# A change to a kernel

A Trainium2 kernel in Tile for eight cores. Each change is traced through the code before it is run; then its result is given, and at the end why.

## The inputs

From the reference program:

~~~python
D_MODEL = 2048
BATCH = 1
SEQ = 256
DEPTH = 1
DEC_BATCH = 1
DEC_SEQ = 256
PAST_LEN = 128
HEAD_DIM = 128
NA_HEADS = 8
GQA_Q_HEADS = 8
GQA_KV_HEADS = 2
GRID_W = 64
NA_ROWS_MAX = 8
NA_COLS = 16
NA_QCOL_BLOCK = 16
NA_KCOL_BLOCK = NA_QCOL_BLOCK + NA_COLS
Q_BLOCK = 128
ROPE_THETA = 10000.0
PLE_DIM = 256
D_FF = -(-8 * D_MODEL // (3 * 256)) * 256
RMS_EPS = 1e-6
NEG_INF = -1e30
NA_WIDTH = NA_HEADS * HEAD_DIM
GQA_Q_WIDTH = GQA_Q_HEADS * HEAD_DIM
GQA_KV_WIDTH = GQA_KV_HEADS * HEAD_DIM
IN_COLS = 3 * NA_WIDTH + GQA_Q_WIDTH + 2 * GQA_KV_WIDTH + 2 * D_MODEL
kernel_name = "hybrid_natten_gqa_sandwich_encoder"
_drawn_inputs = setup_float32
def setup_float32(seed: int = 0) -> dict:
    key = jax.random.key(0)
    ks = jax.random.split(key, 24)
    f32 = jnp.float32
    def w(k, shape, fan_in):
        return jax.random.normal(k, shape, f32) * fan_in ** -0.5
    def gain(k, shape):
        return 1.0 + 0.1 * jax.random.normal(k, shape, f32)
    return {
        "x_prompt": jax.random.normal(ks[0], (BATCH, SEQ, D_MODEL), f32),
        "x_sample": jax.random.normal(ks[1], (DEC_BATCH, DEC_SEQ, D_MODEL), f32),
        "p_prompt": jax.random.normal(ks[2], (DEPTH, BATCH, SEQ, PLE_DIM), f32),
        "p_sample": jax.random.normal(ks[3], (DEPTH, DEC_BATCH, DEC_SEQ, PLE_DIM), f32),
        "g_pre_mix": gain(ks[4], (DEPTH, D_MODEL)),
        "w_in": w(ks[5], (DEPTH, D_MODEL, IN_COLS), D_MODEL),
        "rpb": 0.1 * jax.random.normal(ks[6], (DEPTH, NA_HEADS, 2 * NA_ROWS_MAX - 1, 2 * NA_COLS - 1), f32),
        "g_q": gain(ks[7], (DEPTH, HEAD_DIM)),
        "g_k": gain(ks[8], (DEPTH, HEAD_DIM)),
        "w_branch_a": w(ks[9], (DEPTH, NA_WIDTH, D_MODEL), NA_WIDTH),
        "w_branch_b": w(ks[10], (DEPTH, GQA_Q_WIDTH, D_MODEL), GQA_Q_WIDTH),
        "w_out": w(ks[11], (DEPTH, D_MODEL, D_MODEL), D_MODEL),
        "g_post_mix": gain(ks[12], (DEPTH, D_MODEL)),
        "g_pre_ffn": gain(ks[13], (DEPTH, D_MODEL)),
        "w_ffn_in": w(ks[14], (DEPTH, D_MODEL, 2 * D_FF), D_MODEL),
        "w_ffn_out": w(ks[15], (DEPTH, D_FF, D_MODEL), D_FF),
        "g_post_ffn": gain(ks[16], (DEPTH, D_MODEL)),
        "w_ple": w(ks[17], (DEPTH, PLE_DIM, D_MODEL), PLE_DIM),
        "w_ple_gate": w(ks[18], (DEPTH, D_MODEL, D_MODEL), D_MODEL),
        "g_ple": gain(ks[19], (DEPTH, D_MODEL)),
    }
def setup_float32(seed=0):
    import zlib
    import numpy as np
    out = dict(_drawn_inputs(seed))
    spreads = {}
    factors = {}
    for name, (base, spread) in spreads.items():
        noise = np.random.default_rng([zlib.crc32(name.encode()), seed]).standard_normal(out[name].shape)
        drawn = base * np.exp(spread * noise) if base else spread * noise
        out[name] = __import__('jax').numpy.asarray(drawn.astype(out[name].dtype))
    for name, factor in factors.items():
        out[name] = (out[name] * factor).astype(out[name].dtype)
    return out
def setup_inputs():
    return {k: jnp.asarray(v).astype(jnp.bfloat16) for k, v in setup_float32(0).items()}
~~~

## The kernel

This version passes the check below. Parts that the changes do not touch are left out, as marked.

~~~python
import math
from contextlib import ExitStack
import ml_dtypes
import numpy as np
from concourse import mybir
import concourse.bass as bass
A = mybir.AluOpType
F = mybir.ActivationFunctionType
AX = mybir.AxisListType
BF = mybir.dt.bfloat16
F32 = mybir.dt.float32
G = [list(range(8))]
D = 2048
# ... lines 14 to 21 left out
def rope_tables():
# ... lines 23 to 29 left out
    return np.concatenate(cos + sin, axis=1).astype(np.float32)
# ... lines 31 to 35 left out
def kernel(tc, ins, outs):
    nc = tc.nc
    pid = nc.partition_id()
    V, S, P, T = nc.vector, nc.scalar, nc.gpsimd, nc.tensor
# ... lines 40 to 42 left out
    c_big = nc.inline_tensor(np.concatenate([np.eye(128, dtype=np.float32), na_mask(), rt[0:128], rt[128:256]], axis=1),
# ... lines 44 to 46 left out
    with (
        tc.sbuf_pool(name="wp", bufs=1) as wp,
        tc.sbuf_pool(name="cp", bufs=1) as cp,
        tc.tile_pool(name="dr", bufs=1, space=bass.MemoryType.DRAM) as dr,
        tc.psum_pool(name="pmm", bufs=3) as pmm,
        tc.psum_pool(name="patt", bufs=2) as patt,
        tc.psum_pool(name="ptr", bufs=2) as ptr,
        tc.psum_pool(name="pst", bufs=1) as pst,
    ):
        es = ExitStack()
        tp = ep = es.enter_context(tc.sbuf_pool(name="ep", bufs=2))
        def mm():
            return pmm.tile([128, 2, 256], F32, name="mm")
        chain = []
        def wload(out, in_, depth=4, after=None):
            i = nc.sync.dma_start(out=out, in_=in_)
            if len(chain) >= depth:
                tc.add_manual_dep(i.ins, chain[-depth].ins.name, SYNC, reason="throttle")
            if after is not None:
                tc.add_manual_dep(i.ins, after.ins.name, SYNC, reason="throttle")
            chain.append(i)
# ... lines 68 to 70 left out
        S.dma_start(out=grow[0:16, :], in_=ins["g_pre_mix"][0].rearrange("(k p) -> k p", p=128))
        S.dma_start(out=grow[16:32, :], in_=ins["g_pre_ffn"][0].rearrange("(k p) -> k p", p=128))
        idf = cp.tile([128, 128], F32, name="idf")
        P.dma_start(out=idf[:], in_=c_idf[:, :])
        grow2 = cp.tile([4, 128], BF, name="grow2")
        P.dma_start(out=grow2[0:2, :], in_=ins["g_post_mix"][0].rearrange("(k p) -> k p", p=128))
        P.dma_start(out=grow2[2:4, :], in_=ins["g_post_ffn"][0].rearrange("(k p) -> k p", p=128))
        z = ep.tile([7, 128], BF, name="z", bufs=1)
        V.memset(z[:], 0.0)
        def bc_load(name, src, n):
            t = cp.tile([128, n], BF, name=name)
            a = src[0:1, :]
            P.dma_start(out=t[:], in_=bass.AP(a.tensor, a.offset, [[0, 128], [1, n]]))
            return t
        xin = (ins["x_prompt"][0], ins["x_sample"][0])
        xtok = []
        for s in range(2):
            xt_ = wp.tile([128, 2, D], BF, name=f"xtok{s}", tag="ag", bufs=3)
            xtok.append(xt_)
# ... lines 90 to 92 left out
        wi = ins["w_in"][0]
        def wsl(c0, n):
            return wi[:, bass.ds(c0, n)].rearrange("(k p) n -> p k n", p=128)
# ... lines 96 to 99 left out
        kvh = pid // 4
        quart = pid % 4
        xload(0)
        wload(wg[:, 0:8, 0:256], wsl(pid * 256 + 4608, 256)[:, 0:8, :])
        wload(wg[:, 8:16, 0:256], wsl(pid * 256 + 4608, 256)[:, 8:16, :])
# ... lines 105 to 107 left out
        wload(wqkv[:, :, 0:128], wsl(pid * 128, 128))
        wload(wqkv[:, :, 128:256], wsl(pid * 128 + 1024, 128))
        wload(wqkv[:, :, 256:384], wsl(pid * 128 + 2048, 128))
        wload(wqkv[:, :, 384:512], wsl(pid * 128 + 3072, 128))
        for k in range(0, 16, 8):
            wload(wg[:, k:k + 8, 256:512], wsl(pid * 256 + 6656, 256)[:, k:k + 8, :])
        wpl = wp.tile([128, 2, 256], BF, name="wpl")
        wload(wpl[:], ins["w_ple"][0].rearrange("(k p) n -> p k n", p=128))
        r1 = wp.tile([128, 32, 256], BF, name="r1", tag="r1")
        wba, wo = r1[:, 0:16, :], r1[:, 16:32, :]
        wload(wba[:, 0:8, :], ins["w_branch_a"][0].rearrange("(k p) n -> p k n", p=128))
        wload(wba[:, 8:16, :], ins["w_branch_b"][0].rearrange("(k p) n -> p k n", p=128))
        wor = ins["w_out"][0].rearrange("(k p) n -> p k n", p=128)
        for k in range(0, 16, 8):
            wload(wo[:, k:k + 8, :], wor[:, k:k + 8, :])
        wf = wp.tile([128, 16, 1408], BF, name="wf")
        wfi = ins["w_ffn_in"][0]
        wload(wf[:, :, 704:768], wfi[:, bass.ds(pid * 704 + 5632 + 640, 64)].rearrange("(k p) n -> p k n", p=128), 3)
        for k in range(0, 16, 2):
            for dst, c0, n in ((0, 0, 704), (768, 5632, 640)):
                wload(wf[:, k:k + 2, dst:dst + n],
                      wfi[k * 128:(k + 2) * 128, bass.ds(pid * 704 + c0, n)].rearrange("(k p) n -> p k n", p=128), 3)
        c2 = wp.tile([128, 16384], BF, name="c2", tag="c1")
        wpg = c2[:, 11264:15360].rearrange("p (k n) -> p k n", k=16)
        fB = c2[:, 0:11264].rearrange("p (k n) -> p k n", k=44)
        wpgr = ins["w_ple_gate"][0].rearrange("(k p) n -> p k n", p=128)
        for k in range(0, 16, 4):
            wload(wpg[:, k:k + 4, :], wpgr[:, k:k + 4, :], 2)
        wfo = wp.tile([128, 44, 256], BF, name="wfo", tag="r1")
        def wfo_load(after):
            wfov = ins["w_ffn_out"][0].rearrange("(r f) n -> r f n", f=704)
            for j in range(5):
                for h in range(2):
                    wload(wfo[:, j * 8 + 4 * h:j * 8 + 4 * h + 4, :],
                          wfov[4 * h:4 * h + 4, j * 128:(j + 1) * 128, :].rearrange("r p n -> p r n"), 2, after)
            wrest = wfov[:, 640:704, :].rearrange("(m two) p n -> two p m n", two=2)
            for h in range(2):
                wload(wfo[64 * h:64 * h + 64, 40:44, :], wrest[h], 2, after)
        P.dma_start(out=z[:, 48:79], in_=ins["rpb"][0].rearrange("h a b -> (h a) b")[bass.ds(pid * 15 + 4, 7), :])
        ropek = ep.tile([128, 1, 256], F32, name="ropek", bufs=1)
        P.dma_start(out=ropek[:, 0, :], in_=c_rope[bass.ds((pid % 2) * 128, 128), :])
        gk = bc_load("gk", ins["g_k"], 128)
        gq = bc_load("gq", ins["g_q"], 128)
        cb = ep.tile([128, 576], F32, name="cb", bufs=1)
# ... lines 152 to 155 left out
        P.dma_start(out=rep[:], in_=z[:].rearrange("p (o f) -> p o f", o=1).to_broadcast([7, 64, 128]))
        gple = bc_load("gple", ins["g_ple"], 256)
        ones = cp.tile([128, 1], BF, name="ones")
        V.memset(ones[:], 1.0)
        mh = cp.tile([128, 2], F32, name="mh")
        P.memset(mh[:], -0.5)
        gT = cp.tile([128, 36], F32, name="gT")
        gpm = cp.tile([128, 2], F32, name="gpm")
        pg = ptr.tile([128, 1024], BF, name="tr")
        T.transpose(pg[:, 0:32], grow[:], idb[0:32, 0:32])
        V.tensor_copy(gT[:, 0:32], pg[:, 0:32])
        def post_gains():
            pg = ptr.tile([128, 1024], BF, name="tr")
            T.transpose(pg[:, 0:4], grow2[:], idb[0:4, 0:4])
            V.tensor_copy(gT[:, 32:36], pg[:, 0:4])
            V.tensor_scalar(out=gpm[:], in0=gT[:, 32:34], scalar1=0.5, scalar2=None, op0=A.mult)
        def rstd(dst, ss, n, scale):
            m = tp.tile([128, 2], F32, name="rs_m")
            V.tensor_scalar(out=m[:, 0:n], in0=ss, scalar1=scale, scalar2=EPS, op0=A.mult, op1=A.add)
            return P.tensor_tensor(out=dst, in0=m[:, 0:n], in1=mh[:, 0:n], op=A.pow)
        def bcast(r, name, dt=F32):
            ps = pst.tile([128, 256], F32, name="st")
            for t in range(2):
                T.matmul(ps[:, t * 128:(t + 1) * 128], r[:, t:t + 1].to_broadcast([128, 128]), idf[:], start=True, stop=True)
            o = tp.tile([128, 256], dt, name=name)
            V.tensor_copy(o[:], ps[:])
            return o
        es2 = ExitStack()
        es2.enter_context(tc.manual_schedule(engines={mybir.EngineType.PE, mybir.EngineType.DVE, mybir.EngineType.Activation}))
        xT = wp.tile([128, 16, 512], BF, name="xT")
        rs0 = cp.tile([128, 4], F32, name="rs0")
        rb0 = [None, None]
        def x_sq(s):
            ss4 = tp.tile([128, 2, 2], F32, name="ss4")
            for t in range(2):
                for h in range(2):
                    junk = tp.tile([128, D // 2], BF, name="junk", bufs=1)
                    S.activation(out=junk[:], in_=xtok[s][:, t, h * 1024:(h + 1) * 1024], func=F.Square,
                                 accum_out=ss4[:, h, t:t + 1])
            return ss4
        def x_stage(s, ss4):
            for t in range(2):
                for h in range(2):
                    ps = ptr.tile([128, 8, 128], BF, name="tr")
                    for k in range(8):
                        kk = h * 8 + k
                        T.transpose(ps[:, k, :], xtok[s][:, t, kk * 128:(kk + 1) * 128], idb[:])
                    c = slice((2 * s + t) * 128, (2 * s + t + 1) * 128)
                    V.tensor_tensor(out=xgT[:, h * 8:h * 8 + 8, c], in0=ps[:],
                                    in1=gT[:, h * 8:h * 8 + 8].rearrange("p (k o) -> p k o", o=1).to_broadcast([128, 8, 128]),
                                    op=A.mult)
                    S.copy(xT[:, h * 8:h * 8 + 8, c], ps[:])
            ss = tp.tile([128, 2], F32, name="ssx")
            V.tensor_tensor(out=ss[:], in0=ss4[:, 0, :], in1=ss4[:, 1, :], op=A.add)
            return rstd(rs0[:, 2 * s:2 * s + 2], ss[:], 2, 1.0 / D)
        def rbc(s):
            o = ep.tile([128, 256], F32, name=f"rb0_{s}", bufs=1)
            ps = pst.tile([128, 256], F32, name="st")
            for t in range(2):
                T.matmul(ps[:, t * 128:(t + 1) * 128], rs0[:, 2 * s + t:2 * s + t + 1].to_broadcast([128, 128]), idf[:],
# ... lines 216 to 219 left out
        def b2(ap):
            return ap.rearrange("p (o f) -> p o f", o=1).to_broadcast([128, 2, 256])
        def gate_mm(ps, gi, s, c):
            for k in range(16):
                T.matmul(ps[:, c, :], wg[:, k, gi * 256 + c * 128:gi * 256 + (c + 1) * 128],
                         xgT[:, k, s * 256:(s + 1) * 256], start=(k == 0), stop=(k == 15))
        def gate_fin(ps, gi, s):
            t_ = tp.tile([128, 2, 256], BF, name="gtmp")
            V.tensor_tensor(out=t_[:], in0=ps[:], in1=b2(rb0[s][:]), op=A.mult)
            S.activation(out=tg[:, gi, :, s * 256:(s + 1) * 256], in_=t_[:], func=F.Tanh, scale=0.5)
        ss4 = x_sq(0)
        x_stage(0, ss4)
        ga0 = mm()
# ... lines 233 to 238 left out
        ga1 = mm()
# ... lines 240 to 244 left out
        def rope_tab(tab, g, n):
            C, Sn = tab[:, :, 0:128], tab[:, :, 128:256]
            gb = g[:].rearrange("p (o f) -> p o f", o=1).to_broadcast([128, n, 128])
            P.tensor_tensor(out=C, in0=C, in1=gb, op=A.mult)
            for t in range(n):
                sv = Sn[:, t, :].rearrange("p (a b c) -> p a b c", a=2, b=2)
                gv = g[:].rearrange("p (a b c) -> p a b c", a=2, b=2)
                for b in range(2):
                    P.tensor_tensor(out=sv[:, :, b, :], in0=sv[:, :, b, :], in1=gv[:, :, 1 - b, :], op=A.mult)
            return C, Sn
        def norm_rope(src, n, r, C, Sn, out):
            ss = tp.tile([128, 2], F32, name="ssq")
            jk = tp.tile([128, 128], BF, name="jk")
            for t in range(n):
                S.activation(out=jk[:], in_=src[:, t, :], func=F.Square, scale=r[:, t:t + 1], accum_out=ss[:, t:t + 1])
            t1 = tp.tile([128, 2, 128], F32, name="rt1", bufs=1)
            t2 = tp.tile([128, 2, 128], F32, name="rt2", bufs=1)
            V.tensor_tensor(out=t1[:, 0:n], in0=src, in1=C, op=A.mult)
            fac = tp.tile([128, 2], F32, name="fac")
            rstd(fac[:, 0:n], ss[:, 0:n], n, 1.0 / 128)
            for t in range(n):
# ... lines 266 to 268 left out
                for b in range(2):
                    V.tensor_tensor(out=ov[:, :, b, :], in0=iv[:, :, 1 - b, :], in1=sv[:, :, b, :], op=A.mult)
            V.tensor_tensor(out=t1[:, 0:n], in0=t1[:, 0:n], in1=t2[:, 0:n], op=A.add)
            V.tensor_tensor(out=fac[:, 0:n], in0=fac[:, 0:n], in1=r, op=A.mult)
            for t in range(n):
                V.tensor_scalar(out=out[:, t, :], in0=t1[:, t, :], scalar1=fac[:, t:t + 1], scalar2=None, op0=A.mult)
        Ck, Sk = rope_tab(ropek, gk, 1)
        Cq, Sq = rope_tab(rope, gq, 2)
        with tc.issue_after(pow_b.ins):
            bt = ep.tile([128, 2, 256], BF, name="bt", bufs=1)
            for h in range(2):
                for t in range(2):
                    src = bass.AP(rep.tensor, rep[:].offset + (3 - 2 * t - h) * 8192 + 63, [[127, 64], [8192, 4], [1, 64]])
                    P.dma_start(out=bt[64 * h:64 * h + 64, t, :].rearrange("p (a b) -> p a b", a=4), in_=src)
            ptok = ep.tile([128, 4, 256], BF, name="ptok", tag="junk", bufs=1)
            for s, n in enumerate(("p_prompt", "p_sample")):
                P.dma_start(out=ptok[:, 2 * s:2 * s + 2, :], in_=ins[n][0, 0].rearrange("(t p) f -> p t f", p=128))
        xsel = ep.tile([128, 16, 128], BF, name="xsel", tag="x4k", bufs=1)
        V.tensor_copy(xsel[:], xgT[:, :, bass.ds(quart * 128, 128)])
        rsel = ep.tile([128, 1], F32, name="rsel", bufs=1)
        V.tensor_copy(rsel[:], rs0[:, bass.ds(quart, 1)])
        pkv = mm()
        for k in range(16):
            T.matmul(pkv[:, 0, :], xsel[:, k, :], wqkv[:, k, 512:768], start=(k == 0), stop=(k == 15))
        kvp = ep.tile([128, 2, 128], BF, name="kvp", bufs=1)
        kn = ep.tile([128, 1, 128], BF, name="kn", bufs=1)
        S.mul(kvp[:, 1, :], pkv[:, 0, 128:256], rsel[:])
        norm_rope(pkv[:, 0:1, 0:128], 1, rsel[:], Ck, Sk, kn)
        qk = ep.tile([128, 2, 2, 256], BF, name="qk", bufs=1)
        def qk_proj(s):
            ps = mm()
            for i in range(2):
                for k in range(16):
                    T.matmul(ps[:, i, :], wqkv[:, k, i * 128:(i + 1) * 128], xgT[:, k, s * 256:(s + 1) * 256],
                             start=(k == 0), stop=(k == 15))
            V.tensor_tensor(out=qk[:, s, :, :], in0=ps[:], in1=b2(rb0[s][:]), op=A.mult)
        qk_proj(0)
        pk = ptr.tile([128, 1024], BF, name="tr")
        T.transpose(pk[:, 0:128], kn[:, 0, :], idb[:])
        V.tensor_copy(kvp[:, 0, :], pk[:, 0:128])
        kvall = ep.tile([128, 8, 2, 128], BF, name="kvall", tag="x4k", bufs=1)
        with tc.collective(replica_groups=G, shared_outs=[kvall[:]], sems=1, stream="K") as cc:
            inc = cc.remote_dma_broadcast_einops(kvall[:], kvp[:], remote_sem=cc.sems[0], repeat="R p a f -> S p R a f")
            cc.wait_inc(cc.sems[0], inc, acquire=[kvall[:]])
        kvs = ep.tile([128, 4, 2, 128], BF, name="kvs", bufs=1)
        va = ep.tile([128, 4, 128], BF, name="va", bufs=1)
        qn = ep.tile([128, 4, 128], BF, name="qn", bufs=1)
        qbT = ep.tile([128, 2, 256], BF, name="qbT", bufs=1)
        def vq(s):
            ps = mm()
            for t in range(2):
                tt = 2 * s + t
                for k in range(16):
                    T.matmul(ps[:, t, :], xgT[:, k, tt * 128:(tt + 1) * 128], wqkv[:, k, 256:512],
                             start=(k == 0), stop=(k == 15))
            return ps
        def vq_fin(ps, s):
            for t in range(2):
                S.mul(va[:, 2 * s + t, :], ps[:, t, 0:128], rs0[:, 2 * s + t:2 * s + t + 1])
            norm_rope(ps[:, :, 128:256], 2, rs0[:, 2 * s:2 * s + 2], Cq, Sq, qn[:, 2 * s:2 * s + 2, :])
        def qtr(s):
            pq = ptr.tile([128, 1024], BF, name="tr")
            for t in range(2):
                T.transpose(pq[:, t * 128:(t + 1) * 128], qn[:, 2 * s + t, :], idb[:])
            V.tensor_copy(qbT[:, s, :], pq[:, 0:256])
        biasm = ep.tile([128, 2, 256], F32, name="biasm", bufs=1)
        def scores(s, kind):
            ps = patt.tile([128, 2, 256], F32, name="att")
            for t in range(2):
                if kind == 0:
                    lhs, rhs = qk[:, s, 0, t * 128:(t + 1) * 128], qk[:, s, 1, :]
                else:
                    lhs, rhs = qbT[:, s, t * 128:(t + 1) * 128], kvs[:, 2 * s:2 * s + 2, 0, :]
                T.matmul(ps[:, t, :], lhs, rhs, start=True, stop=True)
            mx = tp.tile([128, 2], F32, name="mx")
            nm = tp.tile([128, 2], F32, name="nm")
            if kind == 0:
                sc = tp.tile([128, 2, 256], F32, name="f512")
                V.scalar_tensor_tensor(out=sc[:], in0=ps[:], scalar=SCALE, in1=biasm[:], op0=A.mult, op1=A.add)
# ... lines 348 to 350 left out
            V.reduce_max(mx[:], src[:], axis=AX.X)
            V.tensor_scalar(out=nm[:], in0=mx[:], scalar1=-es_, scalar2=None, op0=A.mult)
            pe = tp.tile([128, 2, 256], BF, name="pe")
            sm = tp.tile([128, 2], F32, name="sm")
            for t in range(2):
                S.activation(out=pe[:, t, :], in_=src[:, t, :], func=F.Exp, bias=nm[:, t:t + 1], scale=es_,
                             accum_out=sm[:, t:t + 1])
            return pe, sm
        def norm_p(st):
            pe, sm = st
            V.reciprocal(sm[:], sm[:])
            for t in range(2):
                V.tensor_scalar(out=pe[:, t, :], in0=pe[:, t, :], scalar1=sm[:, t:t + 1], scalar2=None, op0=A.mult)
        def p_tr(st):
            pe = st[0]
            pt = ptr.tile([128, 1024], BF, name="tr")
            for kt in range(2):
                for t in range(2):
                    T.transpose(pt[:, kt * 256 + t * 128:kt * 256 + (t + 1) * 128], pe[:, t, kt * 128:(kt + 1) * 128], idb[:])
            pT = tp.tile([128, 2, 256], BF, name="pT")
            V.tensor_copy(pT[:].rearrange("p a b -> p (a b)"), pt[:, 0:512])
            return pT
        STR = ("A", "B")
        def agtile(name):
            return wp.tile([128, 8, 2, 256], BF, name=name, tag="ag", bufs=3)
        atall = [agtile("atall0"), agtile("atall1")]
        def pv(s, kind, pT):
            po = patt.tile([128, 2, 256], F32, name="att")
            for kt in range(2):
                v = va[:, 2 * s + kt, :] if kind == 0 else kvs[:, 2 * s + kt, 1, :]
                T.matmul(po[:, 0, :], v, pT[:, kt, :], start=(kt == 0), stop=(kt == 1))
            at = tp.tile([128, 256], BF, name="at")
            S.copy(at[:], po[:, 0, :])
            full = atall[s]
            with tc.collective(replica_groups=G, shared_outs=[full[:, :, kind, :]], sems=1, stream=f"at{s}{kind}") as cc:
                inc = cc.remote_dma_broadcast_einops(full[:, :, kind, :], at[:], remote_sem=cc.sems[0],
                                                     repeat="R p f -> S p R f")
                cc.wait_inc(cc.sems[0], inc, acquire=[full[:, :, kind, :]])
        eT = cp.tile([128, 4, 256], BF, name="eT")
        def e_mm(s):
            pp = ptr.tile([128, 2, 512], BF, name="tr")
            for t in range(2):
                for k in range(2):
                    T.transpose(pp[:, k, t * 128:(t + 1) * 128], ptok[:, 2 * s + t, k * 128:(k + 1) * 128], idb[:])
            pT2 = tp.tile([128, 2, 256], BF, name="pT")
            V.tensor_copy(pT2[:], pp[:, :, 0:256])
            return pT2
        def e_fin(s, pT2):
            ps = mm()
            for t in range(2):
                for k in range(2):
                    T.matmul(ps[:, t, :], pT2[:, k, t * 128:(t + 1) * 128], wpl[:, k, :], start=(k == 0), stop=(k == 1))
            S.copy(eT[:, 2 * s:2 * s + 2, :], ps[:])
        qk_proj(1)
        V.tensor_tensor(out=biasm[:].rearrange("p a (b c) -> p (a b) c", c=64),
                        in0=bt[:].rearrange("p a (b c) -> p (a b) c", c=64),
                        in1=mask.rearrange("p (o c) -> p o c", o=1).to_broadcast([128, 8, 64]), op=A.add)
        na = [scores(0, 0), None]
        vps = vq(0)
        norm_p(na[0])
        na[1] = scores(1, 0)
        vq_fin(vps, 0)
        vps = vq(1)
        norm_p(na[1])
        pT = p_tr(na[0])
        vq_fin(vps, 1)
        gb = mm()
        gate_mm(gb, 1, 0, 0)
        pv(0, 0, pT)
        qtr(0)
        pT = p_tr(na[1])
        V.tensor_copy(kvs[:], kvall[:, bass.ds(kvh * 4, 4), :, :])
        gate_mm(gb, 1, 0, 1)
        pv(1, 0, pT)
        qtr(1)
        gq0 = scores(0, 1)
        norm_p(gq0)
        gate_fin(gb, 1, 0)
        gb = mm()
        gate_mm(gb, 1, 1, 0)
        gq1 = scores(1, 1)
        pT = p_tr(gq0)
        norm_p(gq1)
        pe0 = e_mm(0)
        pv(0, 1, pT)
        gate_mm(gb, 1, 1, 1)
        pT = p_tr(gq1)
        e_fin(0, pe0)
        pv(1, 1, pT)
        gate_fin(gb, 1, 1)
        pe1 = e_mm(1)
        e_fin(1, pe1)
        es2.close()
        def allgather(dst, src, s):
            with tc.collective(replica_groups=G, shared_outs=[dst[:]], sems=1, stream=STR[s]) as cc:
                inc = cc.remote_dma_broadcast_einops(dst[:], src[:], remote_sem=cc.sems[0], repeat="R p a f -> S p R a f")
                cc.wait_inc(cc.sems[0], inc, acquire=[dst[:]])
# ... lines 448 to 460 stand in the diff
                                 start=(r == 0), stop=(r == 7))
                u = tp.tile([128, 2, 256], F32, name="f512")
# ... lines 463 to 534 stand in the diff
            fall.append(fa)
            fl = tp.tile([128, 5, 256], BF, name="fl", bufs=1)
# ... lines 537 to 623 stand in the diff
~~~

## The check

Each version is built for the chip and then run in the instruction-level simulator with its race detector on. The run must end, and the outputs must be finite and agree with the reference within bounds. A version can fail by a data race, a semaphore race, a deadlock, NaN or inf, wrong values, a read of memory that it has not written, or a refusal by the build. The simulator fills memory that was never written with NaN and refuses most reads of bytes that still belong to an earlier tile. Tile gives a tile its slot at its first write; tiles of one tag take their slots in the order in which the code first writes them, while other ready work may be reordered; a deadlock over slots is found when the kernel is built.

## Change 1, to the kernel above

~~~diff
--- before.py
+++ after.py
@@ -448,13 +448,30 @@
         es.close()
         tp = lp = es.enter_context(tc.sbuf_pool(name="lp", bufs=2, reuse_waits="tile"))
         hloc = lp.tile([128, 2, 512], F32, name="hloc", bufs=1)
-        V.tensor_copy(hloc[:], xT[:, bass.ds(pid * 2, 2), :])
+        es3 = ExitStack()
+        es3.enter_context(tc.manual_schedule(engines={mybir.EngineType.PE, mybir.EngineType.DVE, mybir.EngineType.Activation}))
+        mmc = [0]
+        def mm5():
+            mmc[0] += 1
+            if mmc[0] % 5 in (2, 4):
+                return patt.tile([128, 2, 256], F32, name="att")
+            return mm()
+        def hook(hooks, key):
+            if key in hooks:
+                hooks[key]()
+        def scale_wf(eng, k):
+            if eng is S:
+                S.mul(wf[:, k, :], wf[:, k, :], gT[:, 16 + k:17 + k])
+            else:
+                V.tensor_scalar(out=wf[:, k, :], in0=wf[:, k, :], scalar1=gT[:, 16 + k:17 + k], scalar2=None, op0=A.mult)
         mall = []
+        for k in range(6, 16):
+            scale_wf(S, k)
         for s in range(2):
             ts = slice(s * 256, (s + 1) * 256)
             ps2 = []
             for br in range(2):
-                ps = mm()
+                ps = mm5()
                 for c in range(2):
                     for r in range(8):
                         T.matmul(ps[:, c, :], wba[:, br * 8 + r, c * 128:(c + 1) * 128], atall[s][:, r, br, :],
@@ -463,72 +480,105 @@
                 V.scalar_tensor_tensor(out=u[:], in0=tg[:, br, :, ts], scalar=1.0, in1=ps[:], op0=A.add, op1=A.mult)
                 ps2.append(u)
             m2 = tp.tile([128, 2, 256], BF, name="m2")
-            last_m2 = V.tensor_tensor(out=m2[:], in0=ps2[0][:], in1=ps2[1][:], op=A.add)
+            V.tensor_tensor(out=m2[:], in0=ps2[0][:], in1=ps2[1][:], op=A.add)
             full = agtile(f"mall{s}")
             mall.append(full)
             allgather(full, m2, s)
-        def stat(sq, s, name):
-            ps = pst.tile([128, 256], F32, name="st")
-            for t in range(2):
-                for c in range(2):
-                    T.matmul(ps[:, t:t + 1], sq[:, c, t * 128:(t + 1) * 128], ones[:], start=(c == 0), stop=(c == 1))
-            o = tp.tile([128, 2], F32, name="stl")
-            V.tensor_copy(o[:], ps[:, 0:2])
-            return stat_x(o, s, 1.0 / D)
-        def stat_x(o, s, scale):
-            rec = tp.tile([128, 8, 2], F32, name="strec", bufs=3)
-            with tc.collective(replica_groups=G, shared_outs=[rec[:]], sems=1, stream="s" + STR[s]) as cc:
-                inc = cc.remote_dma_broadcast_einops(rec[:], o[:], remote_sem=cc.sems[0], repeat="R p f -> S p R f")
-                cc.wait_inc(cc.sems[0], inc, acquire=[rec[:]])
-            sm = tp.tile([128, 2], F32, name="stsum")
-            V.reduce_sum(sm[:], rec[:].rearrange("p r t -> p t r"), axis=AX.X)
-            r = tp.tile([128, 2], F32, name="str")
-            rstd(r[:], sm[:], 2, scale)
-            return r
+            for k in ((0, 1, 2, 3), (4, 5))[s]:
+                scale_wf(V, k)
+        V.tensor_copy(hloc[:], xT[:, bass.ds(pid * 2, 2), :])
         def bk(ap, n):
             return ap.rearrange("p (o f) -> p o f", o=1).to_broadcast([128, n, 256])
-        def sandwich(ps, s, gcol, sqs, first):
-            ts = slice(s * 256, (s + 1) * 256)
-            yg = tp.tile([128, 2, 256], F32, name="yg")
-            pay = tp.tile([128, 2, 256], BF, name="pay")
+        class Stat:
+            def __init__(self, s, name, scale=1.0 / D):
+                self.s, self.name, self.scale = s, name, scale
+            def mm(self, sq):
+                ps = pst.tile([128, 256], F32, name="st")
+                for t in range(2):
+                    for c in range(2):
+                        T.matmul(ps[:, t:t + 1], sq[:, c, t * 128:(t + 1) * 128], ones[:], start=(c == 0), stop=(c == 1))
+                o = tp.tile([128, 2], F32, name="stl")
+                V.tensor_copy(o[:], ps[:, 0:2])
+                self.send(o)
+            def send(self, o):
+                self.rec = tp.tile([128, 8, 2], F32, name="strec", bufs=4)
+                with tc.collective(replica_groups=G, shared_outs=[self.rec[:]], sems=1, stream="s" + STR[self.s]) as cc:
+                    inc = cc.remote_dma_broadcast_einops(self.rec[:], o[:], remote_sem=cc.sems[0], repeat="R p f -> S p R f")
+                    cc.wait_inc(cc.sems[0], inc, acquire=[self.rec[:]])
+            def red(self):
+                sm = tp.tile([128, 2], F32, name="stsum")
+                V.reduce_sum(sm[:], self.rec[:].rearrange("p r t -> p t r"), axis=AX.X)
+                self.r = tp.tile([128, 2], F32, name="str")
+                rstd(self.r[:], sm[:], 2, self.scale)
+            def bc(self):
+                ps = pst.tile([128, 256], F32, name="st")
+                for t in range(2):
+                    T.matmul(ps[:, t * 128:(t + 1) * 128], self.r[:, t:t + 1].to_broadcast([128, 128]), idf[:],
+                             start=True, stop=True)
+                return ps
+        class Sandwich:
+            def __init__(self, ps, s, gcol, sqs, name):
+                self.s = s
+                self.yg = tp.tile([128, 2, 256], F32, name="yg")
+                pay = tp.tile([128, 2, 256], BF, name="pay")
+                self.sq = tp.tile([128, 2, 256], BF, name="sq")
+                S.activation(out=self.sq[:], in_=ps[:], func=F.Square, scale=sqs)
+                for c in range(2):
+                    V.tensor_scalar(out=pay[:, c, :], in0=ps[:, c, :], scalar1=gcol[:, c:c + 1], scalar2=None, op0=A.mult)
+                for c in range(2):
+                    S.mul(self.yg[:, c, :], ps[:, c, :], gcol[:, c:c + 1])
+                self.pay, self.name = pay, name
+                self.st = Stat(s, name)
+            def stat_mm(self):
+                self.st.mm(self.sq)
+                self.full = agtile(f"{self.name}all{self.s}")
+                allgather(self.full, self.pay, self.s)
+            def red(self):
+                self.st.red()
+            def bc(self):
+                self.ps = self.st.bc()
+                self.rbb = tp.tile([128, 256], BF, name="rbb")
+                V.tensor_copy(self.rbb[:], self.ps[:])
+            def chunk(self, k0, n):
+                ts = slice(self.s * 256, (self.s + 1) * 256)
+                fv = self.full[:].rearrange("p r c f -> p (r c) f")[:, k0:k0 + n, :]
+                V.tensor_tensor(out=fv, in0=fv, in1=bk(self.rbb[:], n), op=A.mult)
+                V.tensor_tensor(out=xT[:, k0:k0 + n, ts], in0=xT[:, k0:k0 + n, ts], in1=fv, op=A.add)
+            def local(self):
+                ts = slice(self.s * 256, (self.s + 1) * 256)
+                V.tensor_tensor(out=self.yg[:], in0=self.yg[:], in1=bk(self.ps[:], 2), op=A.mult)
+                self.last = V.tensor_tensor(out=hloc[:, :, ts], in0=hloc[:, :, ts], in1=self.yg[:], op=A.add)
+        def sq_h(s):
             sq = tp.tile([128, 2, 256], BF, name="sq")
-            for c in range(2):
-                V.tensor_scalar(out=pay[:, c, :], in0=ps[:, c, :], scalar1=gcol[:, c:c + 1], scalar2=None, op0=A.mult)
-            S.activation(out=sq[:], in_=ps[:], func=F.Square, scale=sqs)
-            for c in range(2):
-                S.mul(yg[:, c, :], ps[:, c, :], gcol[:, c:c + 1])
-            full = agtile(f"{'mix' if first else 'y'}all{s}")
-            allgather(full, pay, s)
-            r = stat(sq, s, "r")
-            rb = bcast(r, "rbf")
-            rbb = tp.tile([128, 256], BF, name="rbb")
-            V.tensor_copy(rbb[:], rb[:])
-            fv = full[:].rearrange("p r c f -> p (r c) f")
-            for q in range(4):
-                V.tensor_tensor(out=fv[:, 4 * q:4 * q + 4, :], in0=fv[:, 4 * q:4 * q + 4, :], in1=bk(rbb[:], 4), op=A.mult)
-                V.tensor_tensor(out=xT[:, 4 * q:4 * q + 4, ts], in0=xT[:, 4 * q:4 * q + 4, ts], in1=fv[:, 4 * q:4 * q + 4, :],
-                                op=A.add)
-            V.tensor_tensor(out=yg[:], in0=yg[:], in1=bk(rb[:], 2), op=A.mult)
-            return V.tensor_tensor(out=hloc[:, :, ts], in0=hloc[:, :, ts], in1=yg[:], op=A.add)
-        with tc.issue_after(last_m2.ins):
-            for k in range(16):
-                V.tensor_scalar(out=wf[:, k, :], in0=wf[:, k, :], scalar1=gT[:, 16 + k:17 + k], scalar2=None, op0=A.mult)
-        r2b = []
-        for s in range(2):
-            ts = slice(s * 256, (s + 1) * 256)
-            ps = mm()
+            S.activation(out=sq[:], in_=hloc[:, :, s * 256:(s + 1) * 256], func=F.Square)
+            return sq
+        def wout(s, hooks):
+            ps = mm5()
             for c in range(2):
                 for k in range(16):
+                    hook(hooks, (c, k))
                     T.matmul(ps[:, c, :], wo[:, k, c * 128:(c + 1) * 128], mall[s][:, k // 2, k % 2, :],
                              start=(k == 0), stop=(k == 15))
-            last_h = sandwich(ps, s, gpm, 0.5, True)
-            sq = tp.tile([128, 2, 256], BF, name="sq")
-            S.activation(out=sq[:], in_=hloc[:, :, ts], func=F.Square)
-            r = stat(sq, s, "r2")
-            r2b.append(bcast(r, "r2b"))
-        wfo_load(last_h)
-        fall, frest = [], []
-        for s in range(2):
+            return ps
+        sa = Sandwich(wout(0, {}), 0, gpm, 0.5, "mix")
+        sb = Sandwich(wout(1, {(0, 8): sa.stat_mm}), 1, gpm, 0.5, "mix")
+        sb.stat_mm()
+        sa.red()
+        sa.bc()
+        sa.chunk(0, 2)
+        sa.chunk(2, 2)
+        sa.local()
+        wfo_load(sa.last)
+        sqa = sq_h(0)
+        sa.chunk(4, 4)
+        r2 = [Stat(0, "r2"), Stat(1, "r2")]
+        r2b = [None, None]
+        def r2_bc(s):
+            ps = r2[s].bc()
+            r2b[s] = tp.tile([128, 256], F32, name="r2b")
+            V.tensor_copy(r2b[s][:], ps[:])
+        fall = []
+        def ffn_in(s, hooks):
             ts = slice(s * 256, (s + 1) * 256)
             fa = fB if s else wp.tile([128, 44, 256], BF, name="fall0", tag="wq_fa")[:]
             fr = tp.tile([64, 8, 256], BF, name="fr", bufs=1)
@@ -537,87 +587,149 @@
             fs = tp.tile([64, 256], BF, name="fs", bufs=1)
             def lhs(gu, j, k):
                 return wf[:, k, gu * 768 + j * 128:gu * 768 + (j + 1) * 128]
-            def evac(psg, psu, dst, n):
+            def evac(j, psg, psu, dst, n):
                 gs = tp.tile([128, 256], BF, name="gs")
                 V.tensor_tensor(out=gs[0:n], in0=psg, in1=r2b[s][0:n], op=A.mult)
                 sl = tp.tile([128, 256], BF, name="sl")
                 S.activation(out=sl[0:n], in_=gs[0:n], func=F.Silu)
-                V.tensor_tensor(out=gs[0:n], in0=sl[0:n], in1=r2b[s][0:n], op=A.mult)
-                V.tensor_tensor(out=dst, in0=psu, in1=gs[0:n], op=A.mult)
-            with tc.collective(replica_groups=G, shared_outs=[fa, fr[:]], sems=6, stream=STR[s]) as cc:
-                def send(j):
-                    if j < 5:
-                        d, sr = fa[:, j * 8:(j + 1) * 8, :], fl[:, j, :]
-                    else:
-                        d, sr = fr[:], fs[:]
-                    inc = cc.remote_dma_broadcast_einops(d, sr, remote_sem=cc.sems[j], repeat="R p f -> S p R f")
-                    cc.wait_inc(cc.sems[j], inc, acquire=[d])
-                pss = [mm(), mm()]
-                for k in range(16):
-                    for j in range(2):
-                        for gu in range(2):
-                            T.matmul(pss[j][:, gu, :], lhs(gu, j, k), xT[:, k, ts], start=(k == 0 and gu == 0), stop=(k == 15),
-                                     skip_group_check=True)
+                V.tensor_tensor(out=gs[0:n], in0=psu, in1=r2b[s][0:n], op=A.mult)
+                V.tensor_tensor(out=dst, in0=sl[0:n], in1=gs[0:n], op=A.mult)
+                if j < 5:
+                    d, sr = fa[:, j * 8:(j + 1) * 8, :], fl[:, j, :]
+                else:
+                    d, sr = fr[:], fs[:]
+                with tc.collective(replica_groups=G, shared_outs=[d], sems=1, stream=f"f{s}{j % 2}") as cc:
+                    inc = cc.remote_dma_broadcast_einops(d, sr, remote_sem=cc.sems[0], repeat="R p f -> S p R f")
+                    cc.wait_inc(cc.sems[0], inc, acquire=[d])
+            pss = [mm5(), mm5()]
+            for k in range(16):
+                hook(hooks, ("k", k))
                 for j in range(2):
-                    evac(pss[j][:, 0, :], pss[j][:, 1, :], fl[:, j, :], 128)
-                    send(j)
-                for j in range(2, 5):
-                    ps = mm()
                     for gu in range(2):
-                        for k in range(16):
-                            T.matmul(ps[:, gu, :], lhs(gu, j, k), xT[:, k, ts], start=(k == 0), stop=(k == 15))
-                    evac(ps[:, 0, :], ps[:, 1, :], fl[:, j, :], 128)
-                    send(j)
-                ps = mm()
-                for k in range(16):
-                    T.matmul(ps[:, 0, :], wf[:, k, 640:768], xT[:, k, ts],
-                             start=(k == 0), stop=(k == 15))
-                evac(ps[0:64, 0, :], ps[64:128, 0, :], fs[:], 64)
-                send(5)
+                        T.matmul(pss[j][:, gu, :], lhs(gu, j, k), xT[:, k, ts], start=(k == 0 and gu == 0), stop=(k == 15),
+                                 skip_group_check=True)
+            hook(hooks, "pair")
+            for j in range(2, 5):
+                ps = mm5()
+                pss.append(ps)
+                for gu in range(2):
+                    for k in range(16):
+                        T.matmul(ps[:, gu, :], lhs(gu, j, k), xT[:, k, ts], start=(k == 0), stop=(k == 15))
+                    hook(hooks, (j, gu))
+                if j == 2:
+                    for jj in range(2):
+                        evac(jj, pss[jj][:, 0, :], pss[jj][:, 1, :], fl[:, jj, :], 128)
+                        hook(hooks, ("e", jj))
+                evac(j, ps[:, 0, :], ps[:, 1, :], fl[:, j, :], 128)
+                hook(hooks, ("e", j))
+            ps = mm5()
+            for k in range(16):
+                T.matmul(ps[:, 0, :], wf[:, k, 640:768], xT[:, k, ts], start=(k == 0), stop=(k == 15))
+            evac(5, ps[0:64, 0, :], ps[64:128, 0, :], fs[:], 64)
+            hook(hooks, "end")
             frv = fr[:].rearrange("p (m two) f -> p two m f", two=2)
-            for h in range(2):
-                V.tensor_copy(fa[64 * h:64 * h + 64, 40:44, :], frv[:, h, :, :])
-        h2t = []
-        for s in range(2):
-            ps = mm()
+            def rest():
+                for h in range(2):
+                    V.tensor_copy(fa[64 * h:64 * h + 64, 40:44, :], frv[:, h, :, :])
+            return rest
+        def h_k8():
+            sa.chunk(8, 4)
+            r2[0].mm(sqa)
+            sa.chunk(12, 4)
+            sb.red()
+        def h_pair():
+            sb.bc()
+            r2[0].red()
+        def h_j3():
+            r2[1].mm(sq_h(1))
+        hooks = {("k", 8): h_k8, "pair": h_pair, (2, 0): lambda: r2_bc(0),
+                 ("e", 0): lambda: sb.local(), ("e", 1): lambda: (sb.chunk(0, 4), sb.chunk(4, 4)),
+                 (3, 0): h_j3, ("e", 2): lambda: (sb.chunk(8, 4), sb.chunk(12, 4)),
+                 ("e", 3): lambda: r2[1].red(), "end": lambda: r2_bc(1)}
+        rest0 = ffn_in(0, hooks)
+        rest1 = ffn_in(1, {("e", 1): rest0})
+        def ffn_out(s, hooks):
+            ps = mm5()
             for kt in range(44):
+                hook(hooks, kt)
                 for c in range(2):
                     T.matmul(ps[:, c, :], wfo[:, kt, c * 128:(c + 1) * 128], fall[s][:, kt, :],
                              start=(kt == 0 and c == 0), stop=(kt == 43), skip_group_check=True)
-            sandwich(ps, s, gT[:, 34:36], 1.0, False)
-        for s in range(2):
-            ts = slice(s * 256, (s + 1) * 256)
-            ps = mm()
-            for k in range(16):
-                for t in range(2):
-                    T.matmul(ps[:, t, :], xT[:, k, s * 256 + t * 128:s * 256 + (t + 1) * 128], wpg[:, k, :],
-                             start=(k == 0 and t == 0), stop=(k == 15), skip_group_check=True)
-            ph = patt.tile([128, 2, 256], F32, name="att")
-            for t in range(2):
-                for c in range(2):
-                    T.transpose(ph[:, t, c * 128:(c + 1) * 128], hloc[:, c, s * 256 + t * 128:s * 256 + (t + 1) * 128], idf[:])
-            ht = tp.tile([128, 2, 256], F32, name="f512")
-            S.copy(ht[:], ph[:])
-            th = tp.tile([128, 2, 256], BF, name="th", tag="pay")
-            S.activation(out=th[:], in_=ps[:], func=F.Tanh, scale=0.5)
-            z2 = tp.tile([128, 2, 256], F32, name="yg")
-            V.scalar_tensor_tensor(out=z2[:], in0=th[:], scalar=1.0, in1=eT[:, 2 * s:2 * s + 2, :], op0=A.add, op1=A.mult)
-            o = tp.tile([128, 2], F32, name="stl")
-            for t in range(2):
-                jk = tp.tile([128, 256], BF, name="jk2", tag="sl")
-                S.activation(out=jk[:], in_=z2[:, t, :], func=F.Square, scale=0.5, accum_out=o[:, t:t + 1])
-            V.scalar_tensor_tensor(out=z2[:], in0=z2[:], scalar=0.5, in1=bk(gple[:], 2), op0=A.mult, op1=A.mult)
-            r = stat_x(o, s, 1.0 / D)
-            of = tp.tile([128, 2, 256], BF, name="of", tag="m2")
-            for t in range(2):
-                V.scalar_tensor_tensor(out=of[:, t, :], in0=z2[:, t, :], scalar=r[:, t:t + 1], in1=ht[:, t, :],
-                                       op0=A.mult, op1=A.add)
-            full = agtile(f"oall{s}")
-            fo = full[:].rearrange("p r c f -> p (r c f)").rearrange("p (t r f) -> p t r f", t=2, r=8)
-            with tc.collective(replica_groups=G, shared_outs=[full[:]], sems=2, stream=STR[s]) as cc:
-                for t in range(2):
-                    inc = cc.remote_dma_broadcast_einops(fo[:, t], of[:, t, :], remote_sem=cc.sems[t], repeat="R p f -> S p R f")
-                    cc.wait_inc(cc.sems[t], inc, acquire=[fo[:, t]])
-            for t in range(2):
-                nc.sync.dma_start(out=outs[s][0, t * 128:(t + 1) * 128, :].rearrange("p (r f) -> p r f", r=8), in_=fo[:, t])
+            return ps
+        ya = Sandwich(ffn_out(0, {40: rest1}), 0, gT[:, 34:36], 1.0, "y")
+        def h_y():
+            ya.bc()
+            for k in range(0, 16, 4):
+                ya.chunk(k, 4)
+            ya.local()
+        yb = Sandwich(ffn_out(1, {6: ya.stat_mm, 24: ya.red, 36: h_y}), 1, gT[:, 34:36], 1.0, "y")
+        yb.stat_mm()
+        class Ple:
+            def __init__(self, s):
+                self.s = s
+                self.ps = mm()
+            def mm(self, k0, n):
+                s = self.s
+                for k in range(k0, k0 + n):
+                    for t in range(2):
+                        T.matmul(self.ps[:, t, :], xT[:, k, s * 256 + t * 128:s * 256 + (t + 1) * 128], wpg[:, k, :],
+                                 start=(k == 0 and t == 0), stop=(k == 15), skip_group_check=True)
+            def z(self):
+                s = self.s
+                th = tp.tile([128, 2, 256], BF, name="th", tag="pay")
+                z2 = tp.tile([128, 2, 256], F32, name="z2", tag="yg")
+                o = tp.tile([128, 2], F32, name="stl")
+                for t in range(2):
+                    S.activation(out=th[:, t, :], in_=self.ps[:, t, :], func=F.Tanh, scale=0.5)
+                for t in range(2):
+                    V.scalar_tensor_tensor(out=z2[:, t, :], in0=th[:, t, :], scalar=1.0, in1=eT[:, 2 * s + t, :],
+                                           op0=A.add, op1=A.mult)
+                for t in range(2):
+                    jk = tp.tile([128, 256], BF, name="jk2", tag="sl")
+                    S.activation(out=jk[:], in_=z2[:, t, :], func=F.Square, scale=0.5, accum_out=o[:, t:t + 1])
+                self.st = Stat(s, "ple")
+                self.st.send(o)
+                V.scalar_tensor_tensor(out=z2[:], in0=z2[:], scalar=0.5, in1=bk(gple[:], 2), op0=A.mult, op1=A.mult)
+                self.z2 = z2
+            def h(self):
+                s = self.s
+                ph = patt.tile([128, 2, 256], F32, name="att")
+                for t in range(2):
+                    for c in range(2):
+                        T.transpose(ph[:, t, c * 128:(c + 1) * 128], hloc[:, c, s * 256 + t * 128:s * 256 + (t + 1) * 128], idf[:])
+                self.ht = tp.tile([128, 2, 256], F32, name="f512")
+                S.copy(self.ht[:], ph[:])
+            def out(self):
+                s = self.s
+                r = self.st.r
+                of = tp.tile([128, 2, 256], BF, name="of", tag="m2")
+                full = agtile(f"oall{s}")
+                fo = full[:].rearrange("p r c f -> p (r c f)").rearrange("p (t r f) -> p t r f", t=2, r=8)
+                for t in range(2):
+                    V.scalar_tensor_tensor(out=of[:, t, :], in0=self.z2[:, t, :], scalar=r[:, t:t + 1], in1=self.ht[:, t, :],
+                                           op0=A.mult, op1=A.add)
+                with tc.collective(replica_groups=G, shared_outs=[full[:]], sems=2, stream=STR[s]) as cc:
+                    for t in range(2):
+                        inc = cc.remote_dma_broadcast_einops(fo[:, t], of[:, t, :], remote_sem=cc.sems[t], repeat="R p f -> S p R f")
+                        cc.wait_inc(cc.sems[t], inc, acquire=[fo[:, t]])
+                for t in range(2):
+                    nc.sync.dma_start(out=outs[s][0, t * 128:(t + 1) * 128, :].rearrange("p (r f) -> p r f", r=8), in_=fo[:, t])
+        pa = Ple(0)
+        pa.mm(0, 16)
+        pa.h()
+        pa.z()
+        yb.red()
+        yb.bc()
+        pb = Ple(1)
+        for k0, n in ((0, 2), (2, 2), (4, 4), (8, 4), (12, 4)):
+            yb.chunk(k0, n)
+            pb.mm(k0, n)
+        yb.local()
+        pb.h()
+        pa.st.red()
+        pa.out()
+        pb.z()
+        pb.st.red()
+        pb.out()
+        es3.close()
         es.close()
~~~

### Trace

1. Inventory, in diff order.
- Hunk 1: `es3` opens `manual_schedule` on PE, DVE and Activation. `mm5` alternates `pmm` (3 slots) and `patt` (2 slots). `scale_wf` puts wf k=6..15 on ScalarE and 0..5 on VectorE. The merge takes `mm5()`.
- Hunk 2: the `hloc` copy moves after the merge. `Stat` and `Sandwich` replace `stat`, `stat_x` and `sandwich`, splitting each into pieces that use `pst` tag "st" (1 slot), "strec" (4), and "yg", "pay", "sq", "rbb", "stl" (2 each). `wout` takes hooks. `r2_bc` and `ffn_in` begin.
- Hunk 3: one collective per FFN block with its own semaphore, on streams `f{s}{j % 2}`. The hook table follows, then `ffn_out` with hooks, the class `Ple`, and `es3.close()`.

2. `mm5` slots. Calls 1 to 4 (merge) give mm, att, mm, att. Call 5 is wout(0) on mm and call 6 is wout(1) on mm. In ffn_in(0), calls 7 to 12 give att, mm, att, mm, mm, att. The two open accumulators are calls 7 (att) and 8 (mm). Call 9 (att) takes the other att slot, which the merge's call 4 used and `u` has already read. Call 10 (mm) takes call 5's slot, read by the constructor of `sa`. Call 12 (att) takes call 7's slot, read by evac 0 before it in PE and DVE order. No accumulator has to wait for a reader that stands behind it.

3. Tag "ag", 3 slots. The first writes run xtok0, xtok1, atall0, atall1, mall0, mall1, mixall0, mixall1, yall0, yall1, oall0, oall1. mixall0 reuses atall1, whose last reader is the s=1 merge. mixall1 reuses mall0, whose last reader is wout(0). yall0 reuses mall1, read by wout(1). yall1 reuses mixall0, whose chunks finish in `h_k8`. oall0 reuses mixall1, and oall1 reuses yall0. Each last reader precedes the new write in program order.

4. Are xT and wf complete when ffn_in(0) reads them? Before the call, `sa.chunk` covers k=0..7. At `("k", 8)` the hook runs before the matmul of k=8 and covers 8..15. For s=1, `sb.chunk` runs at `("e", 0..2)`: `("e", 1)` does 0..7 and `("e", 2)` does 8..15, ahead of ffn_in(1). `wf` is scaled for all 16 k before wout. The `hloc` copy still precedes every chunk that changes xT.

5. "sq", 2 slots: `sa.sq`, `sb.sq`, `sqa`, then `sq_h(1)`. `sqa` needs `sa.sq` released by `sa.stat_mm`, which ran inside wout(1). `sq_h(1)` needs `sb.sq` released by `sb.stat_mm`, which stands before ffn_in. "strec" grows to 4 slots of 64 bytes per partition, which is negligible.

6. Now `pst`: `tc.psum_pool(name="pst", bufs=1)` and the single name "st", so one slot. Each new "st" tile's first PE write must wait until every reader of the former one has finished. Run the sequence.
- `sa.stat_mm`: matmuls, then the `V.tensor_copy(o[:], ps[:, 0:2])`; free. `sb.stat_mm`: the same.
- `sa.bc`: `self.ps = self.st.bc()`. Readers are the `rbb` copy and, through `bk(self.ps[:], 2)`, `sa.local()`. `sa.local()` is called before `r2[0].mm(sqa)` in `h_k8`, so that step is in order.
- `r2[0].mm` at k=8: its `o` copy reads and frees.

7. Next in ffn_in(0): after k=15 comes `hook(hooks, "pair")`, which is `h_pair`. `sb.bc()` writes a new "st" tile and keeps it as `sb.ps`; the copy into `rbb` reads it. Its other reader is `sb.local()`, whose line is `V.tensor_tensor(out=self.yg[:], in0=self.yg[:], in1=bk(self.ps[:], 2), op=A.mult)`. Where is that called? The table says `("e", 0): lambda: sb.local()`.

8. Between the two: at j=2, gu=0 the 16 matmuls are issued, then `hook(hooks, (j, gu))` fires `(2, 0): lambda: r2_bc(0)`. That calls `r2[0].bc()`, which asks for another `pst.tile([128, 256], F32, name="st")`, matmuls into it, and then issues `V.tensor_copy(r2b[s][:], ps[:])` on VectorE. Only after gu=1 does the `if j == 2` branch run evac 0, and after evac 0 the `("e", 0)` hook with `sb.local()`.

9. Can VectorE run `sb.local()` early? Outside a manual schedule it could, since its operands (`yg`, `sb.ps`, `hloc`) do not depend on `r2b`. But `es3` names `mybir.EngineType.DVE` and `PE`, and closes only at the end, so the order written is the order issued. The Trainium skill's PSUM page calls the VectorE queue strict FIFO and says MATMULs start and complete in program order, so nothing at run time reorders them either.

10. Close the cycle. The PE matmul of `r2_bc(0)` needs the only "st" slot. That slot is held by `sb.ps` until the first instruction of `sb.local()` ends on VectorE. That instruction stands behind `V.tensor_copy(r2b[0]...)` in VectorE order, and also behind evac 0, whose `gs` reads `r2b[0]`. The copy needs the PE matmul. Could a second slot help? The pool has `bufs=1`, and `r2_bc` names no other tag. The cycle is PE to slot, slot to `sb.local`, `sb.local` to the copy, copy to PE, on every schedule.

11. Remaining places. ya: `h_y` runs bc, the chunks and local together, so "st" is free before `yb.stat_mm`. yb: `yb.local()` has no later "st" tile behind it. `rest0` runs at `("e", 1)` of ffn_in(1), before j=5 of s=1 sends into the single `fr` slot. `rest1` runs at kt=40 of ffn_out(0), before fall[1] is read. `th` under "pay" and `z2` under "yg" follow finished owners. In `evac`, `psu` and `psg` are each the only PSUM input of their instruction, so the rule of one PSUM tensor input per VectorE instruction holds.

12. Weighing: slots, hooks and data order hold elsewhere. The "st" slot forms a wait cycle between `r2_bc(0)` at `(2, 0)` and `sb.local()` at `("e", 0)` that does not depend on timing. A slot deadlock is found when the kernel is built, so it would be met before any value is computed. The forecast is a deadlock.

Verdict before the run: it deadlocks (chance of passing: 4 in 100).

### Result

The version deadlocked.

~~~text
concourse.bass_interp.DeadlockException: Deadlock detected!
Tile st_1287 (needed by I-1288, InstMatmult from kernel.py::516) is waiting for a slot of tag 'st' (without tag= or offset=, a tile's tag is its name) of pool 'pst' (bufs=1); all of that tag's slots are held by st_1259.
If the tiles on a line above must be live at the same time, raise bufs= for their tag or give some of them another tag.
Core 0, ins I-1289, InstMatmult from kernel.py::516 deadlocked waiting for instruction I-1288, InstMatmult from kernel.py::516 to start in instruction I-1289
Core 0, ins I-1291, InstTensorCopy from kernel.py::579 deadlocked waiting for instruction I-1288, InstMatmult from kernel.py::516 to complete in instruction I-1291
Core 0, ins I-1291, InstTensorCopy from kernel.py::579 deadlocked waiting for instruction I-1289, InstMatmult from kernel.py::516 to complete in instruction I-1291
Core 0, ins I-1292, InstMatmult from kernel.py::617 deadlocked waiting for instruction I-1289, InstMatmult from kernel.py::516 to start in instruction I-1292
Core 0, ins I-1293, InstMatmult from kernel.py::617 deadlocked waiting for instruction I-1292, InstMatmult from kernel.py::617 to start in instruction I-1293
Core 0, ins I-1294, InstMatmult from kernel.py::617 deadlocked waiting for instruction I-1293, InstMatmult from kernel.py::617 to start in instruction I-1294
Core 0, ins I-1298, InstMatmult from kernel.py::617 deadlocked waiting for instruction I-1297, InstMatmult from /opt
~~~

## Trying a fix

Step 10 found this cycle: `st_1287`, wanted by matmul I-1288, is the tile of `r2_bc(0)`, `st_1259` is `sb.ps`, and I-1291 is the `r2b` copy. The patch lets `sb.local()` read `sb.ps` before hook `(2, 0)`; calling it right after `sb.bc()` needs no extra PSUM slot.

~~~diff
--- before.py
+++ after.py
@@ -640,9 +640,10 @@
         def h_pair():
             sb.bc()
+            sb.local()
             r2[0].red()
         def h_j3():
             r2[1].mm(sq_h(1))
         hooks = {("k", 8): h_k8, "pair": h_pair, (2, 0): lambda: r2_bc(0),
-                 ("e", 0): lambda: sb.local(), ("e", 1): lambda: (sb.chunk(0, 4), sb.chunk(4, 4)),
+                 ("e", 1): lambda: (sb.chunk(0, 4), sb.chunk(4, 4)),
                  (3, 0): h_j3, ("e", 2): lambda: (sb.chunk(8, 4), sb.chunk(12, 4)),
                  ("e", 3): lambda: r2[1].red(), "end": lambda: r2_bc(1)}
~~~

Both readers of `sb.ps` now precede the `r2_bc(0)` matmuls, so the one "st" slot is free without waiting for `r2b[0]`. The operands of `sb.local()` are ready by then, and `sq_h(1)` still follows it. The other "st" tiles have their readers before the next write, and no space is added. The remaining risk is a fault in the new FFN streams that the deadlock hid; success is likely. Chance of passing: 82 in 100.

The patched version passed the check.

The pass confirms that, with `sb.local()` called at "pair", the one "st" slot no longer blocks, and that no hidden fault in the FFN streams showed; the patched version was not run on a chip. The patch cures the fault. It gives up the late place of `sb.local()`, which now stands ahead of `r2[0].red()` on VectorE. Copying `self.ps` to SBUF in `bc`, as the old `bcast` did, and letting `local` read the copy is another possible cure, untested.

## Why change 1 failed

The deciding rule, from the message and the code: a new tile waits for a slot of its tag until the holder's last reader is done, and that reader must not be ordered behind the waiter. `es3` fixes the written order on PE and DVE. Before the change, `bcast` copied "st" into SBUF at once and `sandwich` read that copy, so no later reader kept the PSUM slot.

On a chip. The build stops while the instructions are being ordered, so no program exists and nothing reaches a chip.

The trace in hindsight. Steps 7 to 10 decided it, and the result and the passing patched version bear them out. Two details need correction. Step 4 puts `sb.chunk` at `("e", 0..2)`, but `("e", 0)` runs only `sb.local()`; the chunks run at `("e", 1)` and `("e", 2)`, and the conclusion is unaffected. Step 10 says "on every schedule", which is too wide: as step 9 explains, `sb.local()` could run early without `es3`, so the cycle holds for the order that `es3` fixes. Recounted, the `mm5` order in step 2, the "ag" order in step 3, the chunk ranges in step 4 and the 64 bytes of step 5 hold.

To carry over. When a change moves work under a manual schedule and keeps a tile for a later reader, list the tiles of its tag in written order, and check that the tile's last reader is not ordered behind the first write of the tile that takes its slot, directly or through an instruction that waits for that write. With one slot that is the next tile; writing the last reader ahead of that first write is a simple way to meet the rule.
